# A change to a kernel

A Trainium2 kernel in Tile. Each change is traced through the code before it is run; then its result is given, and at the end why.

## The inputs

From the reference program:

~~~python
D_MODEL = 1024
BATCH = 1
SEQ = 512
DEPTH = 2
N_MIXERS = 2
D_FF = 2816
CONV_WIDTH = 3
MLSTM_HEADS = 4
MLSTM_QK_DIM = D_MODEL // 2 // MLSTM_HEADS
MLSTM_V_DIM = D_MODEL // MLSTM_HEADS
MLSTM_CHUNK = 64
MLSTM_IN_DIM = 2 * MLSTM_HEADS * MLSTM_QK_DIM + 2 * MLSTM_HEADS * MLSTM_V_DIM + 2 * MLSTM_HEADS
NORM_EPS = 1e-6
kernel_name = "hybrid_shortconv_mlstm_macaron"
_drawn_inputs = setup_inputs
def setup_inputs(seed: int = 0) -> dict:
    key = jax.random.key(seed)
    ks = jax.random.split(key, 20)
    D, F = D_MODEL, D_FF
    n_conv = (DEPTH + 1) // 2
    n_ml = DEPTH // 2
    nrm = lambda k, shape, scale: jax.random.normal(k, shape, jnp.float32) * scale
    forget_bias = jnp.linspace(3.0, 6.0, MLSTM_HEADS, dtype=jnp.float32)
    b_gates = jnp.concatenate([
        nrm(ks[10], (n_ml, MLSTM_HEADS), 0.1),
        forget_bias[None, :] + nrm(ks[11], (n_ml, MLSTM_HEADS), 0.1)], axis=-1)
    return {
        "x": nrm(ks[0], (BATCH, SEQ, D), 1.0),
        "norm_g": 1.0 + nrm(ks[1], (DEPTH, 3, D), 0.02),
        "ffn_w_gate": nrm(ks[2], (DEPTH, 2, D, F), D ** -0.5),
        "ffn_w_up": nrm(ks[3], (DEPTH, 2, D, F), D ** -0.5),
        "ffn_w_down": nrm(ks[4], (DEPTH, 2, F, D), F ** -0.5),
        "conv_w_in": nrm(ks[5], (n_conv, D, 3 * D), D ** -0.5),
        "conv_w": nrm(ks[6], (n_conv, CONV_WIDTH, D), CONV_WIDTH ** -0.5),
        "conv_w_out": nrm(ks[7], (n_conv, D, D), D ** -0.5),
        "mlstm_w_in": nrm(ks[8], (n_ml, D, MLSTM_IN_DIM), D ** -0.5),
        "mlstm_b_gates": b_gates,
        "mlstm_head_norm": 1.0 + nrm(ks[12], (n_ml, MLSTM_HEADS, MLSTM_V_DIM), 0.02),
        "mlstm_w_out": nrm(ks[9], (n_ml, D, D), D ** -0.5),
        "final_norm_g": 1.0 + nrm(ks[13], (D,), 0.02),
    }
def setup_inputs(seed=0):
    import zlib
    import numpy as np
    out = dict(_drawn_inputs(seed))
    spreads = {}
    factors = {}
    for name, (base, spread) in spreads.items():
        noise = np.random.default_rng([zlib.crc32(name.encode()), seed]).standard_normal(out[name].shape)
        drawn = base * np.exp(spread * noise) if base else spread * noise
        out[name] = __import__('jax').numpy.asarray(drawn.astype(out[name].dtype))
    for name, factor in factors.items():
        out[name] = (out[name] * factor).astype(out[name].dtype)
    return out
~~~

## The kernel

This version passes the check below. Parts that the changes do not touch are left out, as marked.

~~~python
from contextlib import ExitStack
import concourse.bass as bass
import concourse.tile as tile
from concourse import mybir
from concourse._compat import with_exitstack
F32 = mybir.dt.float32
F32R = mybir.dt.float32r
I32 = mybir.dt.int32
AF = mybir.ActivationFunctionType
ALU = mybir.AluOpType
P = 128
S = 512
NT = S // P
D = 1024
KD = D // P
FF = 2816
NF = FF // P
NH = 4
DQK = 128
DV = 256
EPS = 1e-6
CB = 8
VW = DV + 2
VP = (NH * DV + 8) // 3
C_G = 0
C_CW = 48
C_HN = 72
C_BG = 80
# ... lines 29 to 37 stand in the diff
    PSUM = bass.MemoryType.PSUM
# ... lines 39 to 46 stand in the diff
    mmp = ctx.enter_context(tc.tile_pool(name="mmp", bufs=6, space=PSUM))
    smp = ctx.enter_context(tc.tile_pool(name="smp", bufs=2, space=PSUM))
    prm = const.tile([P, C_END], F32, name="prm")
    ident = const.tile([P, P], F32, name="ident")
    tri = const.tile([P, P], F32, name="tri")
    ones = const.tile([P, P], F32, name="ones")
    avg = const.tile([P, 1], F32, name="avg")
    avgr = const.tile([P, P], F32R, name="avgr")
    def gcol(idx, d):
        return prm[:, C_G + idx * KD + d : C_G + idx * KD + d + 1]
# ... lines 57 to 103 stand in the diff
            fetch()
        return loaded[pos["chunk"]]
    def next_block():
        if pos["left"] == 0:
            pos["cur"] = next_chunk()
            pos["left"] = CB
        b = CB - pos["left"]
        pos["left"] -= 1
        wh, wl = pos["cur"]
        return wh[:, b * P : (b + 1) * P], wl[:, b * P : (b + 1) * P]
    def mm3(ps, lh, ll, rh, rl, first, last):
        nc.tensor.matmul(ps, lhsT=lh, rhs=rh, start=first, stop=False)
        nc.tensor.matmul(ps, lhsT=lh, rhs=rl, start=False, stop=False)
        nc.tensor.matmul(ps, lhsT=ll, rhs=rh, start=False, stop=last)
    def group(ps, hs, ls, n):
        for k in range(n):
            wh, wl = next_block()
            mm3(ps, wh, wl, hs[k], ls[k], k == 0, k == n - 1)
    def blk(name, p=P, n=S):
        return blkp.tile([P, 516], F32, tag="blk", name=name)[:p, :n]
    def split(src, name, n=S, p=P):
        h = blkp.tile([P, 516], F32R, tag="blk", name=f"{name}h")[:p, :n]
        l = blkp.tile([P, 516], F32R, tag="blk", name=f"{name}l")[:p, :n]
        nc.scalar.copy(h, src)
        nc.vector.tensor_tensor(l, src, f32(h), op=ALU.subtract)
        return h, l
    def rsqrt(y, t, xm, x, n=None):
# ... lines 131 to 133 left out
        nc.vector.tensor_scalar(
            y.bitcast(I32), t.bitcast(I32), -1.0, float(0x5F3759DF), op0=ALU.mult, op1=ALU.add
        )
        nc.vector.tensor_scalar_mul(xm, x, -0.5)
        for _ in range(3):
            nc.vector.tensor_tensor(t, y, y, op=ALU.mult)
            nc.vector.tensor_tensor(t, t, xm, op=ALU.mult)
            nc.vector.scalar_tensor_tensor(y, t, 1.5, y, op0=ALU.add, op1=ALU.mult)
    def rsqrt_small(x, n, name):
        y, t, xm = (
            sml.tile([P, n], F32, tag=f"rs_{k}", name=f"{name}_{k}") for k in "ytm"
        )
        rsqrt(y, t, xm, x)
        return y
    class Norm:
# ... lines 149 to 168 stand in the diff
            if d == 0:
                self.ss = sml.tile([P, S], F32, tag="ss", bufs=1, name=f"ss{self.idx}")
                if self.idx == 0:
                    nc.gpsimd.tensor_tensor(self.ss, h, h, op=ALU.mult)
                else:
                    nc.scalar.activation(self.ss, h, AF.Square)
            else:
                sq = tmp.tile([P, S], F32, tag="sq", name=f"sq{self.idx}_{d}")
                nc.scalar.activation(sq, h, AF.Square)
                eng = nc.gpsimd if self.idx == 0 else nc.vector
                eng.tensor_tensor(self.ss, self.ss, sq, op=ALU.add)
        def stats(self):
            n = self.idx
            sh = tmp.tile([P, S], F32R, tag="t1", name=f"sh{n}")
            sl = tmp.tile([P, S], F32R, tag="t2", name=f"sl{n}")
            nc.scalar.copy(sh, self.ss)
            nc.vector.tensor_tensor(sl, self.ss, f32(sh), op=ALU.subtract)
            ps = smp.tile([P, 512], F32, tag="sm", name=f"st{n}")
            nc.tensor.matmul(ps, lhsT=avgr, rhs=sh, start=True, stop=False)
            nc.tensor.matmul(ps, lhsT=avgr, rhs=sl, start=False, stop=True)
            self.rb = sml.tile([P, S], F32, tag="rb", bufs=1, name=f"rb{n}")
            t = tmp.tile([P, S], F32, tag="sq", name=f"rt{n}")
            xm = tmp.tile([P, S], F32, tag="sq", name=f"rx{n}")
            nc.vector.tensor_scalar_add(self.ss, ps, EPS)
            rsqrt(self.rb, t, xm, self.ss)
        def columns(self):
            ps = smp.tile([P, 512], F32, tag="sm", name="rcp")
            for t in range(NT):
                nc.tensor.matmul(
                    ps[:, t : t + 1], lhsT=self.rb[0:1, t * P : (t + 1) * P],
                    rhs=ones[0:1, 0:1], start=True, stop=True,
                )
            self.rcol = sml.tile([P, NT], F32, tag="rcol", bufs=1, name="rcol")
# ... lines 202 to 250 stand in the diff
        nc.sync.dma_start(gb, a["g_last"].rearrange("p (h c) -> p h c", h=2))
# ... lines 252 to 257 stand in the diff
                for j in range(0, P, 32):
                    nc.vector.transpose(
                        zt[j : j + 32, :, d * P + i : d * P + i + 32], r[i : i + 32, :, j : j + 32]
                    )
        def product(y, t, k, w):
            wh, wl = w
            kk = (k % 2) * W
# ... lines 265 to 271 stand in the diff
            zo = zg[:, t, :] if hf else o
            sq = tmp.tile([P, S], F32, tag="sq", name=f"fsq{hf}_{t}")
            n = W // 2 if hf else W
# ... lines 275 to 281 stand in the diff
            nc.vector.tensor_tensor(zo, o, gb[:, hf, :], op=ALU.mult)
            z[hf][t] = zo
            if hf == 0:
                nc.vector.tensor_scalar(
                    ss[:, t, 0:1], ss[:, t, 0:1], -0.5 / D, -0.5 * EPS, op0=ALU.mult, op1=ALU.add
                )
                if t == NT - 1:
                    nc.scalar.activation(warm, ss[:, t, 0:1], AF.Sqrt, scale=-2.0)
        def store(t):
            xm, y0, t1 = (
                sml.tile([P, 1], F32, tag=f"rl_{k}", name=f"rl{k}{t}") for k in "xyt"
            )
            for c in (1, 2):
                nc.vector.scalar_tensor_tensor(
                    xm, ss[:, t, c : c + 1], -0.5 / D, ss[:, t, 0:1] if c == 1 else xm,
                    op0=ALU.mult, op1=ALU.add,
                )
            nc.scalar.activation(y0, xm, AF.Sqrt, scale=-2.0)
            nc.vector.reciprocal(y0, y0)
            nc.vector.scalar_tensor_tensor(t1, y0, xm, y0, op0=ALU.mult, op1=ALU.mult)
            nc.vector.scalar_tensor_tensor(y0, t1, 1.5, y0, op0=ALU.add, op1=ALU.mult)
            nc.scalar.activation(z[0][t], z[0][t], AF.Copy, scale=y0)
            nc.vector.tensor_scalar_mul(z[1][t], z[1][t], y0)
            for hf in (1, 0):
                (nc.scalar if hf == 0 else nc.sync).dma_start(
                    out[t * P : (t + 1) * P, hf * W : (hf + 1) * W], z[hf][t]
                )
# ... lines 309 to 321 stand in the diff
        late = [next_chunk() for _ in range(LATE)]
        for t in range(NT):
            for k in range(NF - 2 * LATE, NF):
                product(Y[t], t, k, late[k // 2 - NF // 2])
            gather(1, t, Y[t])
            store(t)
    def conv_mixer(norm, nxt):
        ph, pl = [None] * KD, [None] * KD
        def epilogue(i, C, H, B):
            w = lambda k: prm[:, C_CW + k * KD + i : C_CW + k * KD + i + 1]
            c1 = tmp.tile([P, S], F32, tag="t1", name=f"cc_{i}")
            h1 = tmp.tile([P, S], F32, tag="t2", name=f"ch_{i}")
            u = blkp.tile([P, 516], F32, tag="blk", name=f"cu_{i}")
            nc.vector.memset(u[:, 0:2], 0.0)
            nc.vector.tensor_tensor(c1, C, norm.rb, op=ALU.mult)
            nc.vector.tensor_tensor(h1, H, norm.rb, op=ALU.mult)
            nc.vector.tensor_tensor(u[:, 2 : 2 + S], c1, h1, op=ALU.mult)
            nc.vector.tensor_scalar_mul(c1, u[:, 0:S], w(0))
            for k in (1, 2):
                nc.vector.scalar_tensor_tensor(
                    c1, u[:, k : k + S], w(k), c1, op0=ALU.mult, op1=ALU.add
                )
            nc.vector.tensor_tensor(h1, B, norm.rb, op=ALU.mult)
            nc.vector.tensor_tensor(h1, h1, c1, op=ALU.mult)
            ph[i], pl[i] = split(h1, f"cp_{i}")
        for i in range(KD):
            C = psum(f"C_{i}")
            group(C, norm.xh, norm.xl, KD)
            H = psum(f"H_{i}")
            group(H, norm.xh, norm.xl, KD)
            if i == 0:
                norm.stats()
            B = psum(f"B_{i}")
            group(B, norm.xh, norm.xl, KD)
            epilogue(i, C, H, B)
        for d in range(KD):
            Y = psum(f"CY_{d}")
            group(Y, ph, pl, KD)
            nc.vector.tensor_tensor(res[d], Y, res[d], op=ALU.add)
            nxt(d)
    def mlstm_mixer(norm, nxt):
        xh, xl = norm.xh, norm.xl
        sig = [None] * 8
        ph, pl = [None] * 8, [None] * 8
        vh = [blkp.tile([P, 2, VW], F32R, tag="blk", name=f"vh{n}") for n in range(2 * NT)]
        vl = [blkp.tile([P, 2, VW], F32R, tag="blk", name=f"vl{n}") for n in range(2 * NT)]
# ... lines 368 to 371 left out
        def values(piece):
            V = [psum(f"V{piece}_{t}") for t in range(NT)]
            for c in range(4):
                wh, wl = next_chunk()
                if piece == 0 and c == 2:
                    norm.stats()
                for t in range(NT):
                    ts = slice(t * P, (t + 1) * P)
# ... lines 380 to 387 left out
        def values_out(piece, V):
            for t in range(NT):
                r = norm.rcol[:, t : t + 1]
                lo = piece * VP - 8
                for hd in range(NH):
# ... lines 393 to 396 left out
                    n, cs = (hd // 2) * NT + t, slice(b - hd * DV, e - hd * DV)
# ... lines 398 to 402 left out
        def osig(*ii):
            fins = []
            for i in ii:
                O = psum(f"O_{i}")
# ... lines 407 to 411 left out
                o1 = tmp.tile([P, S], F32, tag="t1", name=f"o1_{i}")
# ... lines 413 to 418 left out
        norm.columns()
        z = sml.tile([P, NT, 8], F32, tag="z", bufs=1, name="z")
        for t in range(NT):
            nc.vector.scalar_tensor_tensor(
                z[:, t, :], V0[t][:, 0:8], norm.rcol[:, t : t + 1], prm[:, C_BG : C_BG + 8],
                op0=ALU.mult, op1=ALU.add,
# ... lines 425 to 427 left out
        zi, zf = z[:, :, 0:NH], z[:, :, NH : 2 * NH]
        def sm16(name):
            return sml.tile([P, NT, NH], F32, tag=name, bufs=1, name=name)
        e, q, lf, s2 = sm16("lg_e"), sm16("lg_q"), sm16("lg_f"), sm16("lg_s")
        nc.vector.scalar_tensor_tensor(e, zf, -1.0, zf, op0=ALU.mult, op1=ALU.max)
        nc.scalar.activation(e, e, AF.Exp, scale=-1.0)
        nc.vector.tensor_scalar_add(q, e, 2.0)
        nc.vector.reciprocal(q, q)
        nc.vector.tensor_tensor(e, e, q, op=ALU.mult)
        nc.vector.tensor_tensor(s2, e, e, op=ALU.mult)
        nc.vector.tensor_scalar(q, s2, 2.0 / 17.0, 2.0 / 15.0, op0=ALU.mult, op1=ALU.add)
        for c in (13, 11, 9, 7, 5, 3):
            nc.vector.tensor_tensor(q, q, s2, op=ALU.mult)
            nc.vector.tensor_scalar_add(q, q, 2.0 / c)
        nc.vector.tensor_tensor(q, q, s2, op=ALU.mult)
        nc.vector.scalar_tensor_tensor(q, q, 2.0, e, op0=ALU.add, op1=ALU.mult)
        nc.vector.scalar_tensor_tensor(lf, zf, 0.0, q, op0=ALU.min, op1=ALU.subtract)
        Mx = cols = sel = ar = mr = None
        def gate_rows():
            nonlocal Mx, sel, ar, mr
            rows = {}
            for nm, src in (("ig", zi), ("lfr", lf)):
                rp = smp.tile([P, 512], F32, tag="sm", name=f"rp_{nm}")
                for t in range(NT):
                    nc.tensor.matmul(
                        rp[0:NH, t * P : (t + 1) * P], lhsT=src[:, t, :], rhs=ident,
                        start=True, stop=True,
                    )
                rows[nm] = blk(nm, NH)
                nc.scalar.copy(rows[nm], rp[0:NH, :])
            ig, lfr = rows["ig"], rows["lfr"]
            Fc, ar, Mx, mr, row1 = (blk(x, NH) for x in ("Fc", "ar", "Mx", "mr", "row1"))
            nc.gpsimd.memset(row1, 1.0)
            sel = blkp.tile([P, 516], F32R, tag="blk", name="sel")[:NH, :S]
            sel = sel.rearrange("p (h c) -> p h c", h=NH)
            for h in range(NH):
                nc.gpsimd.affine_select(
                    out=sel[:, h, :], in_=ones[0:NH, :], compare_op=ALU.is_equal, fill=0.0,
                    base=-h, pattern=[[0, P]], channel_multiplier=1,
                )
            nc.vector.tensor_tensor_scan(Fc, row1, lfr, 0.0, op0=ALU.mult, op1=ALU.add)
            nc.vector.tensor_tensor(ar, ig, Fc, op=ALU.subtract)
            nc.vector.tensor_tensor_scan(Mx, ar, ar, 0.0, op0=ALU.max, op1=ALU.max)
            nc.vector.tensor_tensor_scan(mr, lfr, ig, 0.0, op0=ALU.add, op1=ALU.max)
            nc.scalar.activation(mr, mr, AF.Exp, scale=-1.0)
            Mx = split(Mx, "Mx", p=NH)
        def gate_columns():
            nonlocal cols
            cp = smp.tile([P, 512], F32, tag="sm", name="cp")
            for n, src in enumerate((ar, mr)):
                for t in range(NT):
                    c0 = n * 16 + t * NH
                    nc.tensor.matmul(
                        cp[:, c0 : c0 + NH], lhsT=src[:, t * P : (t + 1) * P],
                        rhs=ident[0:NH, 0:NH], start=True, stop=True,
                    )
            cols = sml.tile([P, 2, NT, NH], F32, tag="cols", bufs=1, name="cols")
            nc.vector.tensor_copy(
                cols, cp[:, :32].rearrange("p (n t h) -> p n t h", n=2, h=NH)
            )
        def qk(hd, between=None):
            o = []
            for nm, sc in (("q", 1.0), ("k", DQK ** -0.5)):
                Q = psum(f"{nm}{hd}")
                group(Q, xh, xl, KD)
                if nm == "q" and between:
                    between()
                q1 = tmp.tile([P, S], F32, tag="t2", name=f"{nm}s{hd}")
                nc.vector.scalar_tensor_tensor(
                    q1, Q, sc, norm.rb, op0=ALU.mult, op1=ALU.mult
                )
                o.append(split(q1, f"{nm}{hd}"))
            return o
        def scores(hd, qs):
            (qh, ql), (kh, kl) = qs
            mb = smp.tile([P, 512], F32, tag="sm", name=f"mb{hd}")
            nc.tensor.matmul(mb, lhsT=sel[:, hd, :], rhs=Mx[0], start=True, stop=False)
            nc.tensor.matmul(mb, lhsT=sel[:, hd, :], rhs=Mx[1], start=False, stop=True)
            mbs = blk(f"mbs{hd}")
            nc.scalar.copy(mbs, mb)
            big = [
                [blkp.tile([P, 516], F32R, tag="blk", name=f"P{x}{hd}_{n}") for n in range(3)]
                for x in "hl"
            ]
            where = [(0, 0), (1, 0), (2, 0), (1, 384)]
            PT = []
            for j in range(NT):
                n = S - j * P
                js = slice(j * P, (j + 1) * P)
                ps = psum(f"S{hd}_{j}")[:, :n]
                mm3(ps, kh[:, js], kl[:, js], qh[:, j * P :], ql[:, j * P :], True, True)
                w = tmp.tile([P, S], F32, tag="t1", name=f"w{hd}_{j}")[:, :n]
                nc.vector.tensor_scalar(
                    w, mbs[:, j * P :], cols[:, 0, j, hd : hd + 1], 0.0,
                    op0=ALU.subtract, op1=ALU.max,
                )
                nc.scalar.activation(w, w, AF.Exp, scale=-1.0)
                nc.vector.tensor_tensor(w[:, :P], w[:, :P], tri, op=ALU.mult)
                nc.vector.tensor_tensor(w, ps, w, op=ALU.mult)
                b, c0 = where[j]
                h, l = big[0][b][:, c0 : c0 + n], big[1][b][:, c0 : c0 + n]
                nc.scalar.copy(h, w)
                nc.vector.tensor_tensor(l, w, f32(h), op=ALU.subtract)
                PT.append((h, l))
            return PT
        def attend(hd, PT):
            hf, hh = hd // 2, hd % 2
            ss = sml.tile([P, NT], F32, tag="hss", name=f"hss{hd}")
            hq = []
            for i in range(NT):
                ps = psum(f"N{hd}_{i}")
                for j in range(i + 1):
                    cs = slice((i - j) * P, (i - j + 1) * P)
                    mm3(
                        ps[:, :VW], PT[j][0][:, cs], PT[j][1][:, cs],
                        vh[hf * NT + j][:, hh, :], vl[hf * NT + j][:, hh, :], j == 0, j == i,
                    )
                dn = sml.tile([P, 1], F32, tag="dn", name=f"dn{hd}_{i}")
                den = ps[:, DV : DV + 1]
# ... lines 547 to 555 left out
                sq = tmp.tile([P, S], F32, tag="sq", name=f"hsq{hd}_{i}")
# ... lines 557 to 566 left out
        def turn(hd, hq):
            for c in range(2):
                vc = hd * 2 + c
                tp = smp.tile([P, 512], F32, tag="sm", name=f"T{hd}_{c}")
                for i in range(NT):
                    nc.tensor.transpose(
                        out=tp[:, i * P : (i + 1) * P],
                        in_=hq[i][:, c * P : (c + 1) * P],
                        identity=ident,
                    )
                o = tmp.tile([P, S], F32, tag="t2", name=f"ho{hd}_{c}")
                nc.vector.scalar_tensor_tensor(
                    o, tp, prm[:, C_HN + vc : C_HN + vc + 1], sig[vc],
                    op0=ALU.mult, op1=ALU.mult,
                )
                ph[vc], pl[vc] = split(o, f"mp{vc}")
# ... lines 583 to 606 left out
        def out_part(Y, blocks, ks):
            for k in ks:
                wh, wl = blocks[k]
# ... lines 610 to 617 left out
        for d in range(KD):
            if d == 0:
                Y = Y0
                out_part(Y, b0, range(6, 8))
            elif d == 1:
                Y = Y1
                out_part(Y, b1, range(6, 8))
            else:
                Y = psum(f"MY_{d}")
                group(Y, ph, pl, KD)
            nc.vector.tensor_tensor(res[d], Y, res[d], op=ALU.add)
            nxt(d)
    res = []
    for d in range(KD):
        r = resp.tile([P, S], F32, tag="res", name=f"res{d}")
        res.append(r)
    nc.vector.memset(ones, 1.0)
    nc.vector.memset(avg, 1.0 / D)
    nc.vector.memset(f32(avgr), 1.0 / D)
# ... lines 637 to 646 left out
    warm = sml.tile([P, 1], F32, tag="warm", bufs=1, name="warm")
    nc.scalar.activation(warm, ones[:, 0:1], AF.Silu)
    wps = smp.tile([P, 512], F32, tag="sm", name="wps")
    for _ in range(WARM):
        nc.tensor.matmul(wps[:, :P], lhsT=avgr, rhs=avgr, start=True, stop=True)
    for step in START:
        if isinstance(step, int):
            nc.sync.dma_start(res[step], a["xT"][step])
        else:
# ... lines 656 to 671 stand in the diff
    mlstm_w_in, mlstm_b_gates, mlstm_head_norm, mlstm_w_out, final_norm_g,
):
    import numpy as np
    import concourse.bacc as bacc
    from concourse.bass_utils import run_bass_kernel_spmd
    def c(t):
# ... lines 678 to 688 stand in the diff
    mw = np.asarray(mlstm_w_in)[0]
    mv = np.concatenate([mw[:, 3072:3080], mw[:, 1024:2048]], axis=1)
    mv = mv.reshape(4, 2, P, 3, VP).transpose(3, 0, 2, 1, 4)
    prm = np.concatenate(
        [
            np.asarray(norm_g).reshape(6 * KD, P).T,
            np.asarray(conv_w)[0].reshape(3 * KD, P).T,
            np.asarray(mlstm_head_norm)[0].reshape(8, P).T,
            np.broadcast_to(np.asarray(mlstm_b_gates)[0][None, :], (P, 8)),
# ... lines 698 to 711 stand in the diff
        "m_qk": cols(mw[:, 0:1024], 8),
        "m_v": c(mv).reshape(3, 4, P, 2 * VP),
        "m_o": cols(mw[:, 2048:3072], 8),
        "m_out": cols(np.asarray(mlstm_w_out)[0], KD),
    }
    nc = bacc.Bacc("TRN2", target_bir_lowering=False, num_devices=1)
    arrays, aps = {}, {}
    for name, arr in ins.items():
        arrays[f"in_{name}"] = arr
        aps[name] = nc.dram_tensor(
            f"in_{name}", arr.shape, mybir.dt.from_np(arr.dtype), kind="ExternalInput"
        ).ap()
    out = nc.dram_tensor("out_y", (S, D), F32, kind="ExternalOutput").ap()
    with tile.TileContext(nc) as tc:
        trunk_kernel(tc, aps, out)
    r = run_bass_kernel_spmd(nc, [arrays], core_ids=[0])
    return np.ascontiguousarray(np.asarray(r.results[0]["out_y"]).reshape(1, S, D))
~~~

## The check

Each version is built for the chip and then run in the instruction-level simulator with its race detector on. The run must end, and the outputs must be finite and agree with the reference within bounds. A version can fail by a data race, a semaphore race, a deadlock, NaN or inf, wrong values, a read of memory that it has not written, or a refusal by the build. The simulator fills memory that was never written with NaN and refuses most reads of bytes that still belong to an earlier tile. Tile gives a tile its slot at its first write; tiles of one tag take their slots in the order in which the code first writes them, while other ready work may be reordered; a deadlock over slots is found when the kernel is built. The race detector takes semaphore waits and drains, with what follows from them, as order. Queue order serves between TensorE's matmuls and transposes, except in the row-tile case below; on another engine it does not order a compute instruction's write after an earlier compute instruction's read, whatever the distance. It also counts as data races, when nothing orders them, two engines on one PSUM bank and 32-partition quadrant, reads included; two matmuls from different row tiles of one tiling mode into one bank and quadrant; and two Pool instructions in which different Q7 cores both read or both write the same 16 partitions, the cores being counted from each operand's start partition. A wait on an engine's compute instruction covers its earlier compute instructions. Most reads of SBUF or PSUM bytes last written under another tensor's name are refused, padding included.

## Change 1, to the kernel above

~~~diff
--- before.py
+++ after.py
@@ -29,9 +29,13 @@
 C_END = 88
 WARM = 18
 START = [
-    0, (0, 0), (1, 0), 1, (2, 0), (3, 0), 2, 3,
-    (0, 1), (1, 1), 4, (2, 1), (3, 1), 5, 6, 7,
+    0, (0, 0), (1, 0), 1, (0, 1), (1, 1), 2, 3,
+    (2, 0), (3, 0), 4, 5, (2, 1), (3, 1), 6, 7,
 ]
+NU = NF // 2
+GROUPS = ((0, 6), (6, NU))
+HT = S // 2
+KH = KD // 2
 @with_exitstack
 def trunk_kernel(ctx: ExitStack, tc: tile.TileContext, a: dict, out: bass.AP):
     nc = tc.nc
@@ -39,8 +43,8 @@
     const = ctx.enter_context(tc.tile_pool(name="const", bufs=1))
     resp = ctx.enter_context(tc.tile_pool(name="resp", bufs=KD))
     xp = ctx.enter_context(tc.tile_pool(name="xp", bufs=1))
-    blkp = ctx.enter_context(tc.tile_pool(name="blkp", bufs=45))
-    rawp = ctx.enter_context(tc.tile_pool(name="rawp", bufs=4))
+    blkp = ctx.enter_context(tc.tile_pool(name="blkp", bufs=41))
+    rawp = ctx.enter_context(tc.tile_pool(name="rawp", bufs=1))
     wp = ctx.enter_context(tc.tile_pool(name="wp", bufs=4))
     tmp = ctx.enter_context(tc.tile_pool(name="tmp", bufs=2))
     sml = ctx.enter_context(tc.tile_pool(name="sml", bufs=2))
@@ -57,47 +61,97 @@
     def f32(t):
         return t.bitcast(F32)
     stream = []
+    def plain(ap):
+        stream.append((None, [ap]))
+    def fast_unit(l, j, u, last):
+        b11, b12, b21, b22 = (a["w_gu"][l, j, u, n] for n in range(4))
+        x, y = ("x", l, j, u), ("y", l, j, u)
+        first_of_group = u in [g[0] for g in GROUPS] or (l, j, u) == (0, 0, 1)
+        stream.append((x, [b22, b12]))
+        stream.append((y, [b11]))
+        if first_of_group:
+            plain(b21)
+        else:
+            plain(a["w_gu"][l, j, u - 1, 3])
+        stream.append((x, [b11]))
+        if not first_of_group:
+            plain(b21)
+        stream.append((y, [b12]))
+        stream.append((x, [b21]))
+        if last:
+            plain(b22)
     for l in range(2):
         for j in range(2):
-            for f in range(NF):
-                stream.append(a["w_gate"][l, j, f])
-                stream.append(a["w_up"][l, j, f])
-            for c in range(NF):
-                stream.append(a["w_last"][c] if (l, j) == (1, 1) else a["w_down"][l, j, c])
+            for g, (u0, u1) in enumerate(GROUPS):
+                for u in range(u0, u1):
+                    if (l, j, u) == (0, 0, 0):
+                        for n in range(4):
+                            plain(a["w_gu"][l, j, u, n])
+                    else:
+                        fast_unit(l, j, u, u == u1 - 1)
+                if (l, j, g) == (1, 1, 1):
+                    for c in range(2 * (u1 - u0)):
+                        plain(a["w_last"][c])
+                else:
+                    for c in range(2 * u0, 2 * u1):
+                        plain(a["w_down"][l, j, c])
             if j == 0 and l == 0:
                 for i in range(KD):
                     for part in (1, 2, 0):
-                        stream.append((a["c_in"][i, part]))
+                        plain((a["c_in"][i, part]))
                 for d in range(KD):
-                    stream.append((a["c_out"][d]))
+                    plain((a["c_out"][d]))
             if j == 0 and l == 1:
                 O = lambda *ii: [a["m_o"][i] for i in ii]
                 QK = lambda h: [a["m_qk"][h], a["m_qk"][4 + h]]
                 V = lambda p: [a["m_v"][p, c] for c in range(4)]
-                stream += V(0) + O(0, 1) + QK(0) + QK(1) + QK(2) + V(1)
-                stream += O(2, 3) + V(2) + QK(3) + O(4, 5) + O(6, 7)
+                for ap in (
+                    V(0) + O(0, 1) + QK(0) + QK(1) + QK(2) + V(1)
+                    + O(2, 3) + V(2) + QK(3) + O(4, 5) + O(6, 7)
+                ):
+                    plain(ap)
                 for d in range(KD):
-                    stream.append(a["m_out"][d])
+                    plain(a["m_out"][d])
     loaded = []
-    pos = {"chunk": -1, "left": 0}
+    pos = {"chunk": -1, "left": 0, "plain": 0}
     LOOK = 3
+    RAW = {"rx": 2, "ry": 1, "rz": 2}
+    chains = {}
+    def raw_tile(tag, n):
+        return rawp.tile([P, CB * P], F32, tag=tag, bufs=RAW[tag], name=f"{tag}{n}")
     def fetch():
         n = len(loaded)
-        w = stream[n].shape[-1]
-        raw = rawp.tile([P, CB * P], F32, tag="raw", name=f"raw{n}")[:, :w]
+        key, aps = stream[n]
+        w = aps[0].shape[-1]
+        if key is None:
+            near = any(k is not None for k, _ in stream[max(0, n - 5) : n + 6])
+            if near:
+                tag = "rz"
+            else:
+                tag = ("rz", "rx", "rz", "rx", "ry")[pos["plain"] % 5]
+                pos["plain"] += 1
+            raw = raw_tile(tag, n)[:, :w]
+            nc.sync.dma_start(raw, aps[0])
+        else:
+            if key not in chains:
+                chains[key] = raw_tile("r" + key[0], n)
+                nc.sync.dma_start(chains[key], aps[0])
+                aps = aps[1:]
+            raw = chains[key]
+            for ap in aps:
+                nc.gpsimd.dma_start(raw, ap, accum_op=ALU.add)
         wh = wp.tile([P, CB * P], F32R, tag="wh", name=f"wh{n}")[:, :w]
         wl = wp.tile([P, CB * P], F32R, tag="wl", name=f"wl{n}")[:, :w]
-        nc.sync.dma_start(raw, stream[n])
         nc.scalar.copy(wh, raw)
         nc.vector.tensor_tensor(wl, raw, f32(wh), op=ALU.subtract)
         loaded.append((wh, wl))
     first = {}
     def fetch_half(n, hf):
         if hf == 0:
-            first[n] = rawp.tile([P, CB * P], F32, tag="raw", name=f"raw{n}")
+            first[n] = raw_tile(("rx", "rx", "rz", "rz")[n], n)
         hs = slice(hf * S, hf * S + S)
         first[n, hf] = first[n][:, hs]
-        nc.sync.dma_start(first[n, hf], stream[n][:, hs])
+        nc.sync.dma_start(first[n, hf], stream[n][1][0][:, hs])
     def next_chunk():
         pos["chunk"] += 1
         while len(loaded) < min(len(stream), pos["chunk"] + 1 + LOOK):
@@ -149,20 +203,85 @@
         def __init__(self, idx):
             self.idx = idx
             self.xh, self.xl = [None] * KD, [None] * KD
+            self.xg = [None] * KD
             self.ss = None
+            self.sp = {}
+        def operands(self):
+            self.xhl = [xp.tile([P, KD, S], F32R, tag=f"x{x}", name=f"x{x}{self.idx}") for x in "hl"]
         def scaled(self, d):
             h = res[d]
             g = gcol(self.idx, d)
             if d == 0:
-                self.xhl = [xp.tile([P, KD, S], F32R, tag=f"x{x}", name=f"x{x}{self.idx}") for x in "hl"]
+                self.operands()
             xh, xl = (x[:, d, :] for x in self.xhl)
             nc.scalar.activation(xh, h, AF.Copy, scale=g)
             nc.vector.scalar_tensor_tensor(
                 xl, h, g, f32(xh), op0=ALU.mult, op1=ALU.subtract
             )
             self.xh[d], self.xl[d] = xh, xl
+        def gained(self, d):
+            self.xg[d] = blk(f"xg{self.idx}_{d}")
+            nc.scalar.activation(
+                self.xg[d], res[d], AF.Copy, scale=gcol(self.idx, d)
+            )
+        def kept(self, d, n=S):
+            if d == 0:
+                self.operands()
+            xh, xl = (x[:, d, :n] for x in self.xhl)
+            nc.scalar.copy(xh, self.xg[d][:, :n])
+            nc.vector.tensor_tensor(xl, self.xg[d][:, :n], f32(xh), op=ALU.subtract)
+            self.xh[d], self.xl[d] = xh, xl
+        def pair(self, kb, which):
+            if (kb, which) not in self.sp:
+                self.sp[kb, which] = [
+                    blkp.tile([P, 516], F32R, tag="blk", name=f"s{which}{x}{self.idx}_{kb}")[:, :S]
+                    .rearrange("p (a t) -> p a t", a=2)
+                    for x in "hl"
+                ]
+            return self.sp[kb, which]
+        def between_tokens(self, kb):
+            x = self.xg[kb]
+            s = tmp.tile([P, S], F32, tag="sq", name=f"s3_{self.idx}_{kb}")[:, :HT]
+            nc.vector.tensor_tensor(s, x[:, :HT], x[:, HT:], op=ALU.subtract)
+            h, l = (t[:, 1, :] for t in self.pair(kb, 1))
+            nc.scalar.copy(h, s)
+            nc.vector.tensor_tensor(l, s, f32(h), op=ALU.subtract)
+        def between_features(self, kb):
+            x, y = self.xg[kb], self.xg[kb + KH]
+            s = tmp.tile([P, S], F32, tag="t1", name=f"s5_{self.idx}_{kb}")
+            s = s.rearrange("p (a t) -> p a t", a=2)
+            q = tmp.tile([P, S], F32, tag="t2", name=f"s4_{self.idx}_{kb}")[:, :HT]
+            nc.vector.tensor_tensor(s[:, 0, :], y[:, HT:], x[:, HT:], op=ALU.subtract)
+            nc.vector.scalar_tensor_tensor(
+                s[:, 1, :], s[:, 0, :], -1.0, x[:, :HT], op0=ALU.mult, op1=ALU.subtract
+            )
+            nc.vector.scalar_tensor_tensor(
+                q, s[:, 1, :], -1.0, y[:, :HT], op0=ALU.mult, op1=ALU.subtract
+            )
+            h, l = self.pair(kb, 0)
+            nc.scalar.copy(h, s)
+            nc.vector.tensor_tensor(l, s, f32(h), op=ALU.subtract)
+            h, l = (t[:, 0, :] for t in self.pair(kb, 1))
+            nc.scalar.copy(h, q)
+            nc.vector.tensor_tensor(l, q, f32(h), op=ALU.subtract)
+        def operand(self, name, kb):
+            if name in ("11", "12", "22"):
+                d = kb + (name[1] == "2") * KH
+                ts = slice(HT, S) if name[0] == "2" else slice(0, HT)
+                return [x[:, d, ts] for x in self.xhl]
+            which, n = {"s5": (0, 0), "s2": (0, 1), "s4": (1, 0), "s3": (1, 1)}[name]
+            return [t[:, n, :] for t in self.pair(kb, which)]
         def feed(self, d):
             self.scaled(d)
+            self.square(d)
+        def feed_fast(self, d):
+            self.gained(d)
+            if d < KH:
+                self.kept(d, HT)
+                self.between_tokens(d)
+            else:
+                self.kept(d)
+                self.between_features(d - KH)
             self.square(d)
         def square(self, d):
             h = res[d]
@@ -202,49 +321,116 @@
             nc.vector.tensor_copy(self.rcol, ps[:, :NT])
     def psum(name):
         return mmp.tile([P, 512], F32, tag="mm", name=name)
+    def fast_product(ps, norm, name, first=False, last=False):
+        wh, wl = next_chunk()
+        for kb in range(KH):
+            xh, xl = norm.operand(name, kb)
+            for f in range(2):
+                o = ps[:, f * HT : (f + 1) * HT]
+                c = slice((kb * 2 + f) * P, (kb * 2 + f + 1) * P)
+                st = first and kb == 0 and f == 0
+                en = last and kb == KH - 1
+                nc.tensor.matmul(o, lhsT=wh[:, c], rhs=xh, start=st, stop=False, skip_group_check=True)
+                nc.tensor.matmul(o, lhsT=wh[:, c], rhs=xl, start=False, stop=False, skip_group_check=True)
+                nc.tensor.matmul(o, lhsT=wl[:, c], rhs=xh, start=False, stop=en, skip_group_check=True)
     def ffn(tag, norm, nxt):
         ph, pl = [None] * NF, [None] * NF
-        def epilogue(f, G, U):
-            gs = tmp.tile([P, S], F32, tag="t1", name=f"gs{tag}_{f}")
-            us = tmp.tile([P, S], F32, tag="t2", name=f"us{tag}_{f}")
-            nc.vector.tensor_tensor(gs, G, norm.rb, op=ALU.mult)
-            nc.scalar.activation(gs, gs, AF.Silu)
-            nc.vector.tensor_tensor(us, U, norm.rb, op=ALU.mult)
-            nc.vector.tensor_tensor(us, us, gs, op=ALU.mult)
-            ph[f], pl[f] = split(us, f"p{tag}_{f}")
-        f0 = 0
-        if tag == "a":
-            ps = [psum(f"{x}a_{f}") for f in range(2) for x in "GU"]
+        def two(t):
+            return t.rearrange("p (f t) -> p f t", f=2)
+        def rb(n):
+            return norm.rb[:, None, n * HT : (n + 1) * HT].to_broadcast([P, 2, HT])
+        def tok(pt, n):
+            return pt[:, :, n * HT : (n + 1) * HT]
+        def late(u, A, g1, pt):
+            fast_product(A, norm, "s4", last=True)
+            nc.vector.scalar_tensor_tensor(
+                tok(pt, 0), two(A), -1.0, two(g1), op0=ALU.mult, op1=ALU.mult
+            )
+            for f in range(2):
+                ph[2 * u + f], pl[2 * u + f] = split(pt[:, f, :], f"p{tag}_{2 * u + f}")
+        def gate(g, n):
+            nc.vector.tensor_tensor(two(g), two(g), rb(n), op=ALU.mult)
+            nc.scalar.activation(g, g, AF.Silu)
+        def unit(u, pend, stats):
+            B = psum(f"B{tag}_{u}")
+            fast_product(B, norm, "s3", first=True)
+            p7 = tmp.tile([P, S], F32, tag="sq", name=f"p7{tag}_{u}")
+            nc.scalar.copy(p7, B)
+            A = psum(f"A{tag}_{u}")
+            fast_product(A, norm, "11", first=True)
+            s1 = tmp.tile([P, S], F32, tag="t1", name=f"s1{tag}_{u}")
+            nc.scalar.copy(s1, A)
+            C = psum(f"C{tag}_{u}")
+            def with12():
+                fast_product(C, norm, "12", first=True, last=True)
+                nc.vector.tensor_tensor(s1, C, s1, op=ALU.add)
+            def with2():
+                u2 = tmp.tile([P, S], F32, tag="t2", name=f"u2{tag}_{u}")
+                fast_product(A, norm, "s2")
+                nc.scalar.copy(u2, A)
+                return u2
+            if pend:
+                late(*pend)
+                u2 = with2()
+                with12()
+            else:
+                with12()
+                u2 = with2()
+            if stats:
+                norm.stats()
+            gate(s1, 0)
+            fast_product(A, norm, "s5")
+            nc.vector.scalar_tensor_tensor(p7, A, -1.0, p7, op0=ALU.mult, op1=ALU.subtract)
+            fast_product(B, norm, "22", last=True)
+            nc.vector.tensor_tensor(u2, B, u2, op=ALU.add)
+            gate(u2, 1)
+            pt = sml.tile([P, 2, S], F32, tag="pt", bufs=1, name=f"pt{tag}_{u}")
+            nc.vector.tensor_tensor(tok(pt, 1), two(p7), two(u2), op=ALU.mult)
+            return u, A, s1, pt
+        def first_unit():
+            ps = [psum(f"{x}a_{f}") for x in "GU" for f in range(2)]
             for k in range(KD):
                 for n in range(4):
-                    wh, wl = (w[:, (k % 4) * P : (k % 4 + 1) * P] for w in first[n, k // 4])
+                    w = first[2 * (k // KH) + n // 2, k % KH // 2]
+                    c = (k % 2 * 2 + n % 2) * P
+                    wh, wl = (x[:, c : c + P] for x in w)
                     mm3(ps[n], wh, wl, norm.xh[k], norm.xl[k], k == 0, k == KD - 1)
                 if k == 5:
+                    for kb in range(KH):
+                        norm.between_tokens(kb)
                     for d in range(KD):
                         norm.square(d)
                     norm.stats()
-            epilogue(0, ps[0], ps[1])
-            epilogue(1, ps[2], ps[3])
-            f0 = 2
-        for f in range(f0, NF):
-            G = psum(f"G{tag}_{f}")
-            group(G, norm.xh, norm.xl, KD)
-            U = psum(f"U{tag}_{f}")
-            group(U, norm.xh, norm.xl, KD)
-            if f == 0:
-                norm.stats()
-            epilogue(f, G, U)
-        if nxt is None:
-            finish(ph, pl)
-            return
-        for d in range(KD):
-            Y = psum(f"Y{tag}_{d}")
-            group(Y, ph, pl, NF)
-            nc.vector.scalar_tensor_tensor(
-                res[d], Y, 0.5, res[d], op0=ALU.mult, op1=ALU.add
-            )
-            nxt(d)
-    def finish(ph, pl):
+            for f in range(2):
+                G, U = ps[f], ps[2 + f]
+                gs = tmp.tile([P, S], F32, tag="t1", name=f"gs{tag}_{f}")
+                us = tmp.tile([P, S], F32, tag="t2", name=f"us{tag}_{f}")
+                nc.vector.tensor_tensor(gs, G, norm.rb, op=ALU.mult)
+                nc.scalar.activation(gs, gs, AF.Silu)
+                nc.vector.tensor_tensor(us, U, gs, op=ALU.mult)
+                ph[f], pl[f] = split(us, f"p{tag}_{f}")
+            for kb in range(KH):
+                norm.between_features(kb)
+        for g, (u0, u1) in enumerate(GROUPS):
+            pend = None
+            for u in range(u0, u1):
+                if tag == "a" and u == 0:
+                    first_unit()
+                else:
+                    pend = unit(u, pend, u == 0)
+            late(*pend)
+            if nxt is None and g == 1:
+                finish(norm, ph, pl, 2 * u0)
+                return
+            for d in range(KD):
+                Y = psum(f"Y{tag}{g}_{d}")
+                group(Y, ph[2 * u0 : 2 * u1], pl[2 * u0 : 2 * u1], 2 * (u1 - u0))
+                y = tmp.tile([P, S], F32, tag="t1", name=f"y{tag}{g}_{d}")
+                nc.vector.scalar_tensor_tensor(y, Y, 0.5, norm.rb, op0=ALU.mult, op1=ALU.mult)
+                nc.vector.tensor_tensor(res[d], y, res[d], op=ALU.add)
+                if g == 1:
+                    nxt(d)
+    def finish(norm, ph, pl, k0):
         W = D // 2
         xl = xp.tile([P, KD, W], F32, tag="xl", name="gz")
         gb, zg = xl[:, 0:2, :], xl[:, 2 : 2 + NT, :]
@@ -252,6 +438,9 @@
         zt = xp.tile([P, NT, D], F32, tag="xh", name="z")
         z = [[zt[:, t, hf * W : (hf + 1) * W] for t in range(NT)] for hf in range(2)]
         ss = sml.tile([P, NT, 3], F32, tag="fss", bufs=1, name="fss")
+        norm.columns()
+        half = sml.tile([P, NT], F32, tag="half", bufs=1, name="half")
+        nc.vector.tensor_scalar_mul(half, norm.rcol, 0.5)
         def turn(d):
             r = res[d].rearrange("p (t c) -> p t c", t=NT)
             for i in range(0, P, 32):
@@ -265,7 +454,7 @@
             ts = slice(t * P, (t + 1) * P)
             mm3(
                 y, ph[k][:, ts], pl[k][:, ts], wh[:, kk : kk + W], wl[:, kk : kk + W],
-                k == 0, k == NF - 1,
+                k == k0, k == NF - 1,
             )
         def gather(hf, t, y):
             o = z[hf][t]
@@ -275,7 +464,7 @@
             for c in range(0, W, n):
                 cs = slice(c, c + n)
                 nc.vector.scalar_tensor_tensor(
-                    o[:, cs], y[:, cs], 0.5, o[:, cs], op0=ALU.mult, op1=ALU.add
+                    o[:, cs], y[:, cs], half[:, t : t + 1], o[:, cs], op0=ALU.mult, op1=ALU.add
                 )
                 q = hf + (c > 0)
                 nc.scalar.activation(sq[:, cs], o[:, cs], AF.Square, accum_out=ss[:, t, q : q + 1])
@@ -309,13 +498,13 @@
         for hf in range(2):
             Y = [psum(f"Yl{hf}_{t}") for t in range(NT)]
             LATE = 4 if hf else 0
-            for c in range(NF // 2 - LATE):
+            for c in range(k0 // 2, NF // 2 - LATE):
                 w = next_chunk()
                 for k in (2 * c, 2 * c + 1):
                     for t in range(NT):
                         product(Y[t], t, k, w)
-                    if hf == 0 and 2 <= k < 2 + KD:
-                        turn(k - 2)
+                    if hf == 0 and k0 + 2 <= k < k0 + 2 + KD:
+                        turn(k - k0 - 2)
             if hf == 0:
                 for t in range(NT):
                     gather(0, t, Y[t])
@@ -656,16 +845,17 @@
             fetch_half(*step)
     for step in START:
         if isinstance(step, int):
-            n[0].scaled(step)
+            n[0].gained(step)
+            n[0].kept(step)
         else:
             first[step] = split(first[step], "fw{}{}".format(*step))
     loaded += [None] * 4
     pos["chunk"] = 3
     ffn("a", n[0], n[1].feed)
-    conv_mixer(n[1], n[2].feed)
-    ffn("b", n[2], n[3].feed)
+    conv_mixer(n[1], n[2].feed_fast)
+    ffn("b", n[2], n[3].feed_fast)
     ffn("c", n[3], n[4].feed)
-    mlstm_mixer(n[4], n[5].feed)
+    mlstm_mixer(n[4], n[5].feed_fast)
     ffn("d", n[5], None)
 def kernel(
     x, norm_g, ffn_w_gate, ffn_w_up, ffn_w_down, conv_w_in, conv_w, conv_w_out,
@@ -678,11 +868,14 @@
         return np.ascontiguousarray(t, dtype=np.float32)
     def cols(w, n):
         return c(np.asarray(w).reshape(KD, P, n, P).transpose(2, 1, 0, 3)).reshape(n, P, CB * P)
-    def ups(w):
-        w = np.asarray(w).reshape(2, 2, KD, P, NF, P)
-        return c(w.transpose(0, 1, 4, 3, 2, 5)).reshape(2, 2, NF, P, CB * P)
+    def quarters(w):
+        w = np.asarray(w).reshape(2, 2, 2, KH, P, NU, 2, P)
+        return w.transpose(0, 1, 5, 2, 4, 3, 6, 7).reshape(2, 2, NU, 2, P, CB * P)
     def downs(w):
         w = np.asarray(w).reshape(2, 2, NF, P, KD, P).transpose(0, 1, 4, 2, 3, 5)
+        w = np.concatenate(
+            [w[:, :, :, 2 * u0 : 2 * u1].reshape(2, 2, -1, P, P) for u0, u1 in GROUPS], axis=2
+        )
         w = w.reshape(2, 2, NF, CB, P, P).transpose(0, 1, 2, 4, 3, 5)
         return c(w).reshape(2, 2, NF, P, CB * P)
     cin = np.asarray(conv_w_in)[0].reshape(KD, P, 3, KD, P).transpose(3, 2, 1, 0, 4)
@@ -698,14 +891,16 @@
         ],
         axis=1,
     )
-    wl = np.asarray(ffn_w_down)[1, 1].reshape(NF // 2, 2, P, 2, D // 2).transpose(3, 0, 2, 1, 4)
+    NL = NU - GROUPS[1][0]
+    wl = np.asarray(ffn_w_down)[1, 1, -NL * 2 * P :]
+    wl = wl.reshape(NL, 2, P, 2, D // 2).transpose(3, 0, 2, 1, 4)
+    gate, up = quarters(ffn_w_gate), quarters(ffn_w_up)
     ins = {
         "xT": c(np.asarray(x)[0].T).reshape(KD, P, S),
         "prm": c(prm),
-        "w_gate": ups(ffn_w_gate),
-        "w_up": ups(ffn_w_up),
+        "w_gu": c(np.stack([gate, up], axis=4)).reshape(2, 2, NU, 4, P, CB * P),
         "w_down": downs(ffn_w_down),
-        "w_last": c(wl).reshape(NF, P, D),
+        "w_last": c(wl).reshape(2 * NL, P, D),
         "g_last": c(np.broadcast_to(np.asarray(final_norm_g)[None, :], (P, D))),
         "c_in": c(cin).reshape(KD, 3, P, CB * P),
         "c_out": cols(np.asarray(conv_w_out)[0], KD),
~~~

### Trace

1. The hunks in order.
- Constants: `START` reordered; `NU` = 11, `GROUPS` = (0,6),(6,11), `HT` = 256, `KH` = 4.
- Pools: `blkp` 45 to 41; `rawp` becomes tags rx 2, ry 1, rz 2.
- Stream: entries are (key, aps); `fast_unit` builds weight sums through accumulating DMAs.
- `fetch`/`fetch_half`: chains held in rx and ry, plain chunks in rz or rotated.
- `Norm`: `xg`, `pair`, `between_tokens`, `between_features`, `operand`, `feed_fast`; tags blk, sq, t1, t2.
- `ffn`: `fast_product`, `unit`, `late`, `first_unit`; PSUM tag mm; tags sq, t1, t2, and new tag pt.
- `finish`: starts at `k0` = 12 with per-token `half`.
- Host: `w_gu`, regrouped `w_down`, shorter `w_last`.

2. Does the stream order match the order of consumption? In a group's first unit the stream gives x, y, b21, x, y, x. `unit` without `pend` takes s3, 11, 12, s2, s5, 22. In a middle unit the stream gives x, y, the previous unit's b22, x, b21, y, x; the code takes s3, 11, late's s4, s2, 12, s5, 22. The last unit appends b22, which `late(*pend)` takes. Unit 1 of (0,0) is treated as a first unit, and its `pend` is None because `first_unit` sets none. The orders agree.

3. Is the algebra right? With blocks n = 0..3 as gate/up for the lower feature half, then gate/up for the upper, b11, b12, b21, b22 are correctly named. The chains give x = b12+b22, then +b11, then +b21; y = b11, then b11+b12.
- s5 = A22-A21, s2 = A21-A22-A11, s4 = A11+A22-A21-A12, s3 = A11-A21.
- s1 = A11·b11 + A12·b21, the gate for the first tokens.
- After s5, bank A holds (A21-A22)b22 - A11·b12 - A11·b22. The line `scalar_tensor_tensor(p7, A, -1.0, p7, ... subtract)` gives A21·b12 + A22·b22.
- B plus u2 gives A21·b11 + A22·b21.
- After s4, A = -(A11·b12 + A12·b22), and `late` negates it.
Both products omit one factor `rb`, restored by `0.5, norm.rb` and by `half`. The values are right.

4. Do the two column halves of a PSUM bank destroy each other? `st = first and kb == 0 and f == 0` sets start on one matmul only. The Trainium skill's PSUM page says that such a matmul clears bits over the whole bank, and later matmuls overwrite where clear and add where set. The f = 1 half therefore overwrites first, then accumulates. The ScalarE reads of A and B between products are mid-group reads, which that page says hardware allows when synchronised; Tile orders them, and every matmul of `fast_product` passes `skip_group_check=True`. Closed.

5. Are the halves left unwritten by `kept(d, HT)` read? For d < 4 only tokens 0..255 are written. `operand` reads d < 4 only for "11", with `slice(0, HT)`; "12" and "22" read d >= 4, written whole. In "a" `kept(step)` writes all 512. Closed.

6. Space. `rawp` grows by 4096 bytes and `pt` adds 4096, plus about 32 for `half`; four blk slots of at least 2064 bytes free at least 8256. The total does not grow.

7. Are 41 blk slots enough in the FFN? Pairs take 4·2·2 = 16 and group 0's `ph`/`pl` take 24, giving 40. Group 1 needs 16 + 20. While `feed_fast` prepares the next norm, 20 + 4 xg + 8 pair tiles + 1 + 2 = 35, ending near 36. In "a", 16 first-weight tiles, 8 xg and 8 pairs make 32; four `ph`/`pl` and two more make at most 38. The mLSTM peak depends on left-out lines and is not settled.

8. Raw slots. One x chain and one y chain per unit, each ending before the next of its key begins, fit rx 2 and ry 1. Nothing waits on a later chunk.

9. The tmp pool has `bufs=2` per tag. Tag t1 in `unit`: s1 of unit u lives until `late(u)` in unit u+1, where the next s1 was already written: two live. At u = 0, s1 and stats' `sh`: two. Tag t2 at u = 0: u2 and `sl`: two. Both fit exactly.

10. Tag sq in `unit`, u = 0, tag "b", where `unit(u, pend, u == 0)` passes stats true. First write: `nc.scalar.copy(p7, B)` takes one slot. Earlier sq tiles (`s3_`, the norm's squares) belong to finished work and release theirs. Then `norm.stats()` runs and asks for two more tiles: `t = tmp.tile([P, S], F32, tag="sq", ...)` and `xm = tmp.tile([P, S], F32, tag="sq", ...)`. Are p7, t and xm live together?
- In `rsqrt`, t is read by the `0x5F3759DF` line, then `tensor_scalar_mul(xm, x, -0.5)` first writes xm, then the loop still uses `t` and `xm` together in `tensor_tensor(t, t, xm, ...)`. So t cannot be released before xm has a slot, whatever the three left-out lines hold.
- p7 is written again and read after stats, finally in `tensor_tensor(tok(pt, 1), two(p7), two(u2), op=ALU.mult)`.
- That instruction needs u2 after `gate(u2, 1)`, which multiplies by `rb(1)`, a view of `norm.rb`.
- `norm.rb` is the y of `rsqrt`, finished only by the loop that reads xm.
Three live tiles, two slots.

11. Can reordering escape this? xm needs either t's or p7's slot. t's release follows the loop that needs xm. p7's release follows the multiply that needs `rb`, and so xm. p7 is first written before t and xm in code order, and tiles of one tag get their slots in that order. The cycle stands: xm waits on p7, p7 on u2, u2 on rb, rb on xm.

12. Does tag "a" escape? There u = 0 goes to `first_unit`, which holds no p7 when it calls stats, and units 1 to 5 pass stats false. The cycle therefore first stands in ffn "b", and again in "c" and "d". The original epilogue ran after stats and held no sq tile, so two slots served there.

13. Remaining places. `late` uses pt with `bufs=1`; `late(u)` precedes the next pt write. In `finish`, `norm.columns()` reads `rb` before `half`, and `k == k0` starts each bank. `w_last` holds 2·5 = 10 chunks, matching five per column half. No other fault appears in these lines.

14. Weighing: the arithmetic, stream order and operand coverage close. The sq slots do not: three mutually dependent tiles share two slots on every schedule. The cycle over slots is found when the kernel is built, before any simulation, so the forecast is a deadlock.

Verdict before the run: it deadlocks (chance of passing: 3 in 100).

### Result

The version deadlocked.

~~~text
DeadlockException: Deadlock detected!
Tile rx2_4991 (needed by I-4995, InstTensorScalarPtr from kernel.py::191) is waiting for a slot of tag 'sq' of pool 'tmp' (bufs=2); all of that tag's slots are held by p7b_0_4884, rt2_4990.
Tile rx155_5678 (needed by I-5679, InstDMACopy from kernel.py::138) is waiting for a slot of tag 'rx' of pool 'rawp' (bufs=2); all of that tag's slots are held by rx141_5208, rx148_5443.
Tile s1b_2_5371 (needed by I-5372, InstTensorCopy from kernel.py::362) is waiting for a slot of tag 't1' of pool 'tmp' (bufs=2); all of that tag's slots are held by s1b_0_4916, s1b_1_5136.
Tile rz157_5743 (needed by I-5744, InstDMACopy from kernel.py::134) is waiting for a slot of tag 'rz' of pool 'rawp' (bufs=2); all of that tag's slots are held by rz150_5508, rz152_5576.
Tile wh147_5414 (needed by I-5416, InstTensorCopy from kernel.py::145) is waiting for a slot of tag 'wh' of pool 'wp' (bufs=4); all of that tag's slots are held by wh140_5179, wh143_5275, wh144_5310, wh146_5375.
Tile ry156_5712 (needed by I-5713, InstDMACopy from kernel.py::138) is waiting for a slot of tag 'ry' of pool 'rawp' (bufs=1); all of that tag's slots are held by ry149_5477.
If the tiles on a line above must be live at the same time, raise bufs= for their tag or give some of them another tag.
  line 920, in kernel: with tile.TileContext(nc) as tc:
~~~

## Trying a fix

Steps 10 to 12 found this fault. In the message's first line, `rx2_4991` is xm, needed by I-4995, the `tensor_scalar_mul`; `p7b_0_4884` and `rt2_4990` hold both `sq` slots. Reusing `self.ss` for xm removes the third tile and adds no space.

~~~diff
--- before.py
+++ after.py
@@ -308,7 +308,6 @@
             self.rb = sml.tile([P, S], F32, tag="rb", bufs=1, name=f"rb{n}")
             t = tmp.tile([P, S], F32, tag="sq", name=f"rt{n}")
-            xm = tmp.tile([P, S], F32, tag="sq", name=f"rx{n}")
             nc.vector.tensor_scalar_add(self.ss, ps, EPS)
-            rsqrt(self.rb, t, xm, self.ss)
+            rsqrt(self.rb, t, self.ss, self.ss)
         def columns(self):
             ps = smp.tile([P, 512], F32, tag="sm", name="rcp")
~~~

Only p7 and t then need `sq`, so two slots suffice. The multiply by -0.5 overwrites `self.ss` in place; the printed loop reads only xm, and `sh` and `sl` were taken earlier. The left-out lines of `rsqrt` likely only form t from x. The main risk is the mLSTM, whose peak on 41 `blk` slots rests partly on left-out lines and was never reached. That leaves real doubt, but passing is more likely. Chance of passing: 72 in 100.

The patched version passed the check.

The run confirms that two `sq` slots suffice and that reusing `self.ss` keeps the values within bounds; it was not run on a chip. The patch cures the slot cycle and gives up no part of the change. The try's reading of the left-out `rsqrt` lines was a guess. The mLSTM now builds and runs with 41 `blk` slots. `bufs=3` for `sq` would also break the cycle, but it needs 2048 bytes more in each partition, and the printed lines show that this much space is not free; it was not run.

## Why change 1 failed

Tiles of one tag that must be live together cannot exceed its `bufs`; otherwise the build finds a deadlock. Here the last read of p7 depends on `norm.rb`, the result of the helper that still needs a slot. The passed run bears this out: the other waiting tags were backed up behind that cycle. Before the change `unit` and its p7 did not exist, so no FFN tile held `sq` across stats.

On a chip. The build stops while the instructions are being ordered, so no program exists and nothing reaches a chip.

The trace in hindsight. The forecast was right. Step 10 decided it, with the cycle closed in step 11, and both hold. Step 12's claim that ffn "b" is the first place also agrees with the message.

Step 7's 35 is the count at d = 4 only; by the same count d = 7 holds 20 + 2 xg + 16 pair tiles = 38, a higher figure which the step misses and which still fits 41.

Step 7 left the mLSTM peak open because of left-out lines, and the failing build stopped in "b". The patched version ran through the mLSTM and "d" and passed, so the slots suffice there. Its outputs within bounds also bear out the algebra and the stream order of steps 2 and 3.

To carry over. When a change keeps a new tile alive across a call to a helper that takes tiles of the same tag, count the new tile together with the helper's simultaneously live tiles against that tag's `bufs`, and check whether the new tile's last read depends on the helper's result.
